# A change to a kernel

A Trainium2 kernel in raw Bass. Each change is traced through the code before it is run; then its result is given, and at the end why.

## The inputs

From the reference program:

~~~python
D_MODEL = 1024
BATCH = 1
SEQ = 256
DEPTH = 2
MEM_LEN = 256
GROUP_WIDTH = D_MODEL // 2
D_MIX = 3 * GROUP_WIDTH
MOBA_HEAD_DIM = 64
MOBA_HEADS = GROUP_WIDTH // MOBA_HEAD_DIM
MOBA_BLOCK = 256
MOBA_TOPK = 3
MOBA_Q_CHUNK = 16
HGRN_HEAD_DIM = 128
HGRN_HEADS = GROUP_WIDTH // HGRN_HEAD_DIM
HGRN_CHUNK = 64
MEM_HEAD_DIM = 128
MEM_HEADS = GROUP_WIDTH // MEM_HEAD_DIM
ROPE_THETA = 500000.0
ROPE_DIM = MOBA_HEAD_DIM // 4
NORM_EPS = 1e-6
IN_COLS = 3 * GROUP_WIDTH + 3 * GROUP_WIDTH + GROUP_WIDTH + D_MIX
CHUNK = 64
RMS_EPS = 1e-6
DN_HEADS = 4
DN_DK = 128
DN_DV = 128
DN_CONV = 4
DN_QKV = 2 * DN_HEADS * DN_DK + DN_HEADS * DN_DV
DN_VAL = DN_HEADS * DN_DV
RET_HEADS = 4
RET_DK = 128
RET_DV = 128
RET_QK = RET_HEADS * RET_DK
RET_VAL = RET_HEADS * RET_DV
ROPE_BASE = 10000.0
GN_EPS = 1e-5
POOL_WINDOWS = (2, 4, 8, 16)
POOL_GROUPS = 4
POOL_GROUP = 128
POOL_WIDTH = POOL_GROUPS * POOL_GROUP
N_BRANCH = 3
D_FF = -(-8 * D_MODEL // (3 * 256)) * 256
def setup_inputs(seed=0):
    out = dict(first_inputs(seed))
    for name, value in second_inputs(seed + 1).items():
        if name != "x":
            out[name + "_2"] = value
    return out
def setup_inputs(seed=0):
    import zlib
    import numpy as np
    out = dict(_drawn_inputs(seed))
    spreads = {}
    factors = {'moba_q_norm': 8.0,
     'moba_k_norm': 8.0,
     'hgrn_o_norm': 3.495,
     'mem_norm_g': 8.0,
     'mem_q_norm': 8.0,
     'mem_k_norm': 8.0,
     'hgrn_lb_logits': 3.122,
     'dn_out_norm_2': 3.759,
     'ret_out_norm_2': 3.28}
    for name, (base, spread) in spreads.items():
        noise = np.random.default_rng([zlib.crc32(name.encode()), seed]).standard_normal(out[name].shape)
        drawn = base * np.exp(spread * noise) if base else spread * noise
        out[name] = __import__('jax').numpy.asarray(drawn.astype(out[name].dtype))
    for name, factor in factors.items():
        out[name] = (out[name] * factor).astype(out[name].dtype)
    return out
~~~

## The kernel

This version passes the check below. Parts that the changes do not touch are left out, as marked.

~~~python
import numpy as np
import concourse.bass as bass
from concourse import mybir
import collections
from contextlib import ExitStack
P = 128
S = 256
TT = S // P
D = 1024
KD = D // P
DEPTH = 2
G = D // 2
MEM = 256
F32_COLS = 512
NH_A, DH_A = 8, 64
NH = 4
# ... lines 17 to 30 left out
CONST_AT = {}
_at = 0
for _n, _w in CONST_WIDTHS:
    CONST_AT[_n] = (_at, _w)
    _at += _w
CONST_COLS = _at
# ... lines 37 to 44 left out
def shape_constants():
# ... lines 46 to 50 left out
    upper = (i[:, None] <= i[None, :])
# ... lines 52 to 141 left out
SPLIT = SPLIT_A | RING_MIX | {f"B{l}.{g}" for l in range(DEPTH) for g in ["M0", "M1"] + [f"F{j}" for j in range(FF_G)] + ["E0", "E1"]}
# ... lines 143 to 167 left out
def mixer_program(nc, w, out):
    F = mybir.dt.float32
    FR = mybir.dt.float32r
# ... lines 171 to 174 left out
    with ctx:
        def sb(name, shape, dt=F):
            return ctx.enter_context(nc.sbuf_tensor(name, shape, dt))
        def sem(name):
            return ctx.enter_context(nc.semaphore(name))
        wt = sb("wt", [P, SLOTS, UNIT_K, F32_COLS])
        wt_byte = nc.sbuf_base - 4 * SLOTS * UNIT_K * F32_COLS
        ARENA = 38400
        arena = sb("arena", [P, ARENA])
        arena_byte = nc.sbuf_base - 4 * ARENA
        x = sb("x", [P, TT, D])
        hT = sb("hT", [P, TT, KD, P])
        hT_byte = nc.sbuf_base - 4 * TT * KD * P
        const = sb("const", [P, CONST_COLS])
        const_byte = nc.sbuf_base - 4 * CONST_COLS
        assert (const_byte - arena_byte) % (4 * LINE) == 0
        cols = sb("cols", [P, COL_A_ROWS + COL_B_ROWS])
        rot = sb("rot", [P, 2, 4, ROT])
        pos = sb("pos", [P, TT], mybir.dt.int32)
        small = sb("small", [P, 512])
        rs_in = sb("rs_in", [P, 40])
        rs_out = sb("rs_out", [P, 40])
        minus_half = sb("minus_half", [P, 32])
        g_qk = sb("g_qk", [P, DEPTH, 2, DH_A])
        a_log = sb("a_log", [P, DEPTH, NH])
# ... lines 200 to 205 stand in the diff
        ident, upper, ones = C("ident"), C("upper"), C("ones")
        level = C("level").rearrange("p (n i) -> p n i", n=len(LEVELS))
        band = C("band").rearrange("p (g b t) -> p g b t", g=4, b=3)
        early_turns = C("causal")[:, P:3 * P]
        upper_lower = const[:, CONST_AT["upper"][0]:CONST_AT["upper"][0] + 4 * P].rearrange("p (t i) -> p t i", t=2)[:, :, 0:P]
        lower = upper_lower[:, 1]
        assert CONST_AT["causal"][0] == CONST_AT["upper"][0] + 2 * P
        decay_c = C("ret_decay").rearrange("p (b h t) -> p b h t", b=2, h=NH)
        def region(at, *shape):
            n = int(np.prod(shape))
            assert at + n <= ARENA
            v = arena[:, at:at + n]
            if len(shape) == 1:
                return v
            names = "abcd"[:len(shape)]
            return v.rearrange(f"p ({' '.join(names)}) -> p {' '.join(names)}",
                               **{c: s for c, s in zip(names[:-1], shape[:-1])})
# ... lines 223 to 256 left out
        b_ml, b_kb, b_kt, b_wt, b_ss, b_vn, b_qd, b_eg = (take(1024), take(1024), take(512), take(512), take(512),
                                                          take(1024), take(512), take(512))
        b_rst, b_gr, b_gm, b_mh = take(1536), take(512), take(1024), take(1024)
        b_tmp, b_mx, b_pw, b_gf = take(1024), take(1024), take(512), take(1024)
        b_turn = take(512)
        assert at <= ARENA, at
        xT3, cT3 = region(b_x, 12, S), region(b_c, 12, S)
        conv = region(b_x, 12, S)
        kT, decT, atT = region(b_x + 1024, TT, NH, P), region(b_x + 2048, TT, NH, P), region(b_c + 2048, TT, NH, P)
# ... lines 266 to 272 stand in the diff
        ktl, wT_, ss_ = region(b_kt, NH, P), region(b_wt, NH, P), region(b_ss, NH, P)
        vn, qd, eg = region(b_vn, TT, NH, P), region(b_qd, NH, P), region(b_eg, NH, P)
        rst, rst_late = region(R2["K"], 2, NH, P), region(R2["Q"], NH, P)
        mx, t8 = region(R2["Q"], 4, S), region(R2["RK"], 8, P)
        g_mp, g_fp = region(b_e + 2048, D), region(b_gf, D)
        pw = region(b_pw, 4, P)
        late_turns = region(b_turn, 4 * P)
        def turn(n):
            v = early_turns[:, (n - 1) * P:n * P] if n < 3 else late_turns[:, (n - 3) * P:(n - 2) * P]
            return v[:, None, :].to_broadcast([P, NH, P])
        xs2 = region(b_e, TT, D)
        sq2 = region(b_e, 2048)
        sg = region(b_tmp, 2, 2, S)
# ... lines 286 to 291 stand in the diff
        mix_hi = [part(f"mix_hi{i}", [b_rst, b_gm][i], UNIT_K, F32_COLS) for i in range(MIX_HI)]
        mix_hT_hi = part("mix_hT_hi", b_tmp, TT, KD, P)
        mix_hT_rest = nc.alloc_sbuf_tensor_at("mix_hT_rest", [P, TT, KD, P], FR, offset=hT_byte)
        first_hi = [part("first_hi0", a_hi, UNIT_K, F32_COLS),
                    nc.alloc_sbuf_tensor_at("first_hi1", [P, UNIT_K, F32_COLS], FR, offset=const_byte + 4 * CONST_AT["cos"][0])]
        assert CONST_AT["ret_decay"][0] - CONST_AT["cos"][0] == UNIT_K * F32_COLS
        out_hi = [part(f"out_hi{i}", at_, UNIT_K, F32_COLS) for i, at_ in enumerate((a_qs, a_km))]
        mem_hi, mem_rest = part("mem_hi", a_PT, TT, KD, P), part("mem_rest", a_memT, TT, KD, P)
        first_hT_hi = part("first_hT_hi", R1["QH"], TT, KD, P)
        final_hi = part("final_hi", R1["QH"], UNIT_K, F32_COLS)
# ... lines 302 to 307 stand in the diff
        mres = region(R2["Q"], TT, D)
        po_hi, po_rest = part("po_hi", R2["K"], 4, S), part("po_rest", R2["PU"], 4, S)
        ret_hi, ret_rest = part("ret_hi", R2["RV"], TT, 4, P), part("ret_rest", R2["RQ"], TT, 4, P)
        dn_hi, dn_rest = part("dn_hi", R2["RG"], TT, 4, P), part("dn_rest", R2["Q"], TT, 4, P)
        sum_hi = [part(f"sum_hi{j}", R2[f"G{4 + j}"], TT, 4, P) for j in range(2)]
        sum_rest = [part(f"sum_rest{j}", R2[f"G{2 + j}"], TT, 4, P) for j in range(2)]
        staged_at = {"B0.RQ": (a_memh, a_memT), "B1.RQ": (R2["V"], R2["RQ"]), "B0.F0": (R2["RV"], R2["PU"]), "B1.F0": (R2["RV"], R2["PU"])}
        staged_raw = {at_: region(at_, UNIT_K, F32_COLS) for ats in staged_at.values() for at_ in ats}
        staged_rest = {at_: part(f"staged_rest{at_}", at_, UNIT_K, F32_COLS) for at_ in staged_raw}
# ... lines 317 to 326 left out
        gp = ctx.enter_context(nc.psum_tensor("gp", [P, 4, F32_COLS], F))
        mp = ctx.enter_context(nc.psum_tensor("mp", [P, 4, F32_COLS], F))
        loaded = {n: sem("loaded_" + n) for n in ("ident", "const", "const2", "gain0", "rows", "rows_b", "x", "mem0", "mem1", "gain1", "early", "late", "ba", "flips", "lower", "masks")}
# ... lines 330 to 342 left out
        def sig(name):
            if name not in named:
                named[name] = sem(name)
            return named[name]
# ... lines 347 to 350 left out
        def bank(step, *dims):
            v = mp[:, STEP_NO[step] % 4]
            if len(dims) == 2:
                n = dims[0] * dims[1]
                return v[:, 0:n].rearrange("p (a b) -> p a b", a=dims[0])
            return v[:, 0:dims[0]] if dims else v
# ... lines 357 to 455 left out
        def _(sp):
            sp.dma_start(const[:, 0:P], w["shape_constants"][:, 0:P]).then_inc(loaded["ident"], 16)
            for t in range(TT):
                sp.dma_start(region(a_S, TT, D)[:, t], w["mem"][0, t * P:(t + 1) * P, :]).then_inc(loaded[f"mem{t}"], 16)
# ... lines 460 to 462 left out
            for u in range(1, len(UNITS)):
                if u == 2:
                    sp.dma_start(x[:, :, :], w["x"][0].rearrange("(t p) d -> p t d", p=P)).then_inc(loaded["x"], 16)
                    for name, src in (("norm_g", "norm_g"), ("mix_pre", "mix_pre_norm_2"), ("ffn_pre", "ffn_pre_norm_2"),
                                      ("lb", "hgrn_lb_logits"), ("pool_scale", "pool_scale_2")):
                        r0, k = COL_A[name]
                        sp.dma_start(small[r0:r0 + DEPTH * k, 0:P], w[src].rearrange("l (k p) -> (l k) p", p=P)).then_inc(loaded["rows"], 16)
                    sp.dma_start(small[0:TAP_ROWS, P:2 * P], w["dn_conv_2"].rearrange("l w (k p) -> (l w k) p", p=P)).then_inc(loaded["rows_b"], 16)
                    for name, src in (("ret_g", "ret_out_norm_2"), ("do_g", "dn_out_norm_2"), ("mq_g", "mem_q_norm"), ("mk_g", "mem_k_norm"),
                                      ("ho_g", "hgrn_o_norm")):
                        r0, k = COL_B[name]
                        sp.dma_start(small[r0:r0 + DEPTH * k, P:2 * P], w[src].rearrange("l (k p) -> (l k) p", p=P)).then_inc(loaded["rows_b"], 16)
                if u == SLOTS + 1:
                    for c0, c1 in ((P, CONST_AT["cos"][0]), (CONST_AT["ret_decay"][0], CONST_AT["inv_freq"][0])):
                        sp.dma_start(const[:, c0:c1], w["shape_constants"][:, c0:c1]).then_inc(loaded["const"], 16)
                    c0 = LATER_AT["lower"][0]
                    sp.dma_start(flips, w["shape_constants"][:, c0:c0 + 2 * P]).then_inc(loaded["flips"], 16)
                    sp.dma_start(pos[:, :], w["positions"][0].rearrange("(t p) -> p t", p=P), allow_slow_non_contiguous=True).then_inc(loaded["gain1"], 16)
                    sp.dma_start(C("inv_freq"), w["shape_constants"][:, CONST_AT["inv_freq"][0]:CONST_COLS]).then_inc(loaded["gain1"], 16)
                    for l in range(DEPTH):
                        for dst, src in ((g_qk[:, l, 0], "moba_q_norm"), (g_qk[:, l, 1], "moba_k_norm"), (a_log[:, l], "dn_A_log_2"),
                                         (dt_bias[:, l], "dn_dt_bias_2")):
                            sp.dma_start(dst, w[src][l:l + 1].to_broadcast([P, dst.shape[1]])).then_inc(loaded["gain1"], 16)
                        sp.dma_start(w_ba[:, l], w["w_in_2"][l, :, BA_COL:BA_COL + 8].rearrange("(k p) n -> p k n", p=P)).then_inc(loaded["ba"], 16)
                if u in STAGED_UNITS:
# ... lines 488 to 494 left out
                    else:
                        sp.wait_ge(w_used, halves_until(last_unit(f"B{l - 1}.F{FF_G - 1}")))
                elif RING_AT[u] >= SLOTS:
                    sp.wait_ge(w_used, halves_until(RING_UNITS[RING_AT[u] - SLOTS]))
                if u == last_unit(f"A{DEPTH - 1}.O1") + SLOTS + 2:
                    c0 = LATER_AT["lower"][0]
                    sp.dma_start(lower, w["shape_constants"][:, c0:c0 + P]).then_inc(loaded["lower"], 16)
                if u == last_unit(f"A{DEPTH - 1}.O1") + 2 * SLOTS + 3:
                    c0 = LATER_AT["turn"][0]
                    for dst, c1 in ((early_turns, c0), (late_turns, c0 + 2 * P)):
                        sp.dma_start(dst, w["shape_constants"][:, c1:c1 + dst.shape[1]]).then_inc(loaded["masks"], 16)
                if u == last_unit(f"A{DEPTH - 1}.O1") + 2 * SLOTS + 2:
                    c0, c1 = CONST_AT["cos"][0], CONST_AT["ret_decay"][0]
                    sp.dma_start(const[:, c0:c1], w["shape_constants"][:, c0:c1]).then_inc(loaded["const2"], 16)
# ... lines 509 to 515 left out
        def _(pe):
            state = {"unit": 0, "step": 0}
            def begin(step, *waits):
                n = STEP_NO[step]
                assert n == state["step"], (step, STEPS[state["step"]])
                state["step"] += 1
                if n >= 4:
                    pe.wait_ge(step_read[n % 4], n // 4)
                for wait in waits:
                    pe.wait_ge(*wait)
            def end(ins):
                ins.then_inc(step_done, 1)
            def transposes(step, tiles, *waits):
                begin(step, *waits)
                for j, tile in enumerate(tiles):
                    last = nc.tensor.transpose(bank(step)[:, P * j:P * j + P], tile, ident)
                end(last)
            def split_part(n, t_range, tile_ready=None, terms=(0, 1, 2)):
# ... lines 534 to 542 left out
                if group in BY_COLUMN:
                    h_hi, h_rest = columns_of(group)
                    for k in range(k1, k1 + nk):
                        for c in range(4):
                            o = group_bank(group, c // 2)[:, S * (c % 2):S * (c % 2) + S]
                            for i, (a, b) in enumerate(((hi, h_hi), (hi, h_rest), (rest, h_hi))):
                                last = nc.tensor.matmul(o, a[:, k, P * c:P * c + P], b[:, :, k0 + k, :],
                                                        start=(k0 + k == 0 and c % 2 == 0 and i == 0),
                                                        stop=(k0 + k == KD - 1 and i == 2), skip_group_check=True)
                else:
                    for t in t_range:
                        if tile_ready is not None:
                            pe.wait_ge(*tile_ready(t))
                        for k in range(k1, k1 + nk):
                            kk = k0 + k
                            s_hi, s_rest = rows_of(group, kk, t)
                            for i in terms:
                                a, b = ((s_hi, hi), (s_hi, rest), (s_rest, hi))[i]
                                last = nc.tensor.matmul(group_bank(group, t), a, b[:, k, :],
# ... lines 562 to 575 left out
            def split_tail(count, between={}, signal=True, banks_of=None, rows=None):
                first = state["unit"]
                state["unit"] += count
                for t in range(TT):
                    for u in range(first, first + count):
# ... lines 581 to 594 left out
                        for n in range(parts_until(u - 1), parts_until(u)):
                            if (t, u - first, "halfway") in between and n > parts_until(u - 1):
                                between[t, u - first, "halfway"]()
                            last = split_part(n, (t,), terms=(2,) if rounded_first else (0, 1, 2))
                            if t == TT - 1:
                                last.then_inc(w_used, 1)
                        if t == 0 and signal and GROUPS[g][0][3:] in ("M0", "O0") and u == last_unit(GROUPS[g][0]):
                            last.then_inc(sig("first_half"), 1)
                    if t == 0 and signal:
                        last.then_inc(sig("first_tile"), 1)
# ... lines 605 to 629 left out
            pe.wait_ge(loaded["ident"], 16)
# ... lines 631 to 652 left out
            for l in range(DEPTH):
# ... lines 654 to 669 left out
                def hg_quad(step, keys, queries):
                    for h in range(NH):
                        last = nc.tensor.matmul(bank(step)[:, P * h:P * h + P], keys(h), queries(h), start=True, stop=True)
# ... lines 673 to 691 left out
                def mem_scores():
                    for h in range(NH):
                        begin(s(f"ms{h}"), read_out(s("kmT0")), read_out(s("kmT1")), read_out(s("qmT0")), read_out(s("qmT1")))
                        for t in range(TT):
                            last = nc.tensor.matmul(bank(s(f"ms{h}"), TT, MEM)[:, t, :].rearrange("p (a b) -> p a b", a=TT),
# ... lines 697 to 701 left out
                def mem_values():
                    for t in range(TT):
                        begin(s(f"om{t}"), *[read_out(s(f"mpt{h}")) for h in range(4)])
                        pe.wait_ge(group_read[GROUP_NO[s("VM")] % 2], GROUP_NO[s("VM")] // 2 + 1)
                        for h in range(NH):
                            for st in range(TT):
                                last = nc.tensor.matmul(bank(s(f"om{t}"))[:, P * h:P * h + P], mprT[:, h, 2 * t + st, :],
                                                        reg("A", "VM")[:, st, P * h:P * h + P], start=(st == 0), stop=(st == 1))
                        end(last)
                def hg_values():
                    for t in range(TT):
                        begin(s(f"hgo{t}"), read_out(s("hg0_0")), read_out(s("hg0_1")), read_out(s("hg8")), read_out(s("ihr")))
                        for h in range(NH):
# ... lines 715 to 717 left out
                            last = nc.tensor.matmul(o, hst[:, t, h, :], reg("A", "IH")[:, t, P * h:P * h + P], start=(t == 0), stop=True)
# ... lines 719 to 723 left out
                def attn_values():
                    for t in range(TT):
                        begin(s(f"oa{t}"), *[read_out(s(f"pt{h}")) for h in range(4, 8)])
                        pe.wait_ge(group_read[GROUP_NO[s("VA")] % 2], GROUP_NO[s("VA")] // 2 + 1)
                        for h in range(8):
                            for st in range(t + 1):
                                last = nc.tensor.matmul(bank(s(f"oa{t}"))[:, DH_A * h:DH_A * (h + 1)],
# ... lines 731 to 785 left out
            for l in range(DEPTH):
# ... lines 787 to 791 left out
                begin(s("ba"), (sig("ba_split"), 1))
                for k in range(KD):
                    for i, h_part in enumerate((mix_hT_hi, mix_hT_rest)):
                        last = nc.tensor.matmul(bank(s("ba"), TT, P)[0:16], w_ba_parts[:, l, k, :], h_part[:, :, k, :],
                                                start=(k == 0 and i == 0), stop=(k == KD - 1 and i == 1))
                end(last)
                split_units(s("Q"), 1)
                begin(s("bat"), read_out(s("ba")))
                for t in range(TT):
                    last = nc.tensor.transpose(bank(s("bat"))[:, 16 * t:16 * t + 16], ba_rows[0:16, P * t:P * t + P], ident[0:16, 0:16])
                end(last)
                split_units(s("Q"), 1)
                split_units(s("K"), 1)
                begin(s("cg"), (sig("gates_ready"), l + 1), (loaded["lower"], 16))
# ... lines 806 to 816 stand in the diff
                split_units(s("RV"), 2)
                split_units(s("PU"), 1)
                for j in range(3):
                    for t in range(TT):
                        transposes(s(f"bT{j}{t}"), [conv[:, 4 * j + q, t * P:t * P + P] for q in range(4)],
                                   (sig("conv_done"), 3 * l + j + 1))
                split_units(s("PU"), 1)
                split_units(s("RG"), 1)
# ... lines 825 to 827 left out
                for n in ("mm", "at"):
                    for t in range(TT):
                        begin(s(f"{n}{t}"), read_out(s(f"kT{t}")))
                        for h in range(NH):
                            k_t = kT[:, t, h, :]
                            right = conv[:, h, t * P:t * P + P] if n == "at" else k_t[:, ::-1] if t == 1 else k_t
                            last = nc.tensor.matmul(bank(s(f"{n}{t}"))[:, P * h:P * h + P], k_t, right, start=True, stop=True)
                        end(last)
                split_units(s("DZ"), 1)
                def quad(step, lhs, rhs, *waits):
                    begin(step, *waits)
                    for h in range(NH):
                        last = nc.tensor.matmul(bank(step)[:, P * h:P * h + P], lhs(h), rhs(h), start=True, stop=True)
                    end(last)
# ... lines 842 to 854 left out
                def retention_values():
                    for t in range(TT):
                        begin(s(f"ro{t}"), *[read_out(s(f"rs{i}")) for i in range(3)])
                        for h in range(NH):
# ... lines 859 to 861 left out
                            last = nc.tensor.matmul(o, (rst[:, 0, h, :], rst_late[:, h, :])[t], reg("B", "RV")[:, t, P * h:P * h + P],
                                                    start=(t == 0), stop=True)
                        end(last)
                def pool_means():
                    pu = reg("B", "PU")
                    for i in range(2):
                        begin(s(f"pm{i}"), (loaded["const2"], 16))
                        for q in range(2):
# ... lines 870 to 873 left out
                            last = nc.tensor.matmul(o[:, P:S], pu[:, 1, P * g:P * g + P], band[:, g, 2, :], start=False, stop=True)
                        end(last)
                def pool_mix():
                    for i in range(2):
                        begin(s(f"py{i}"), read_out(s(f"pm{i}")), (loaded["early"], 16 * (l + 1)))
                        for q in range(2):
                            last = nc.tensor.matmul(bank(s(f"py{i}"), 2, S)[:, q, :], pw[:, 2 * i + q, :], mx[:, 2 * i + q, :], start=True, stop=True)
# ... lines 881 to 918 left out
                for h in range(NH):
                    last = nc.tensor.matmul(bank(s("vn1"))[:, P * h:P * h + P], wT_[:, h, :], ss_[:, h, :], start=False, stop=(h == NH - 1),
# ... lines 921 to 927 left out
                for h in range(NH):
                    nc.tensor.matmul(bank(s("do1"))[:, P * h:P * h + P], qd[:, h, :], ss_[:, h, :], start=True, stop=False)
                    last = nc.tensor.matmul(bank(s("do1"))[:, P * h:P * h + P], atT[:, 1, h, :], vn[:, 1, h, :], start=False, stop=True)
# ... lines 931 to 971 left out
        def _(act):
# ... lines 973 to 1023 left out
            act.dma_start(small[0:16, 0:P], w["mem_norm_g"].rearrange("l (k p) -> (l k) p", p=P)).then_inc(loaded["gain0"], 16)
# ... lines 1025 to 1027 left out
            def square_memory(t):
                act.wait_ge(loaded[f"mem{t}"], 16)
# ... lines 1030 to 1045 left out
            for l in range(DEPTH):
# ... lines 1047 to 1083 left out
                if l == 0:
                    act.wait_ge(loaded["x"], 16)
# ... lines 1086 to 1197 left out
            for l in range(DEPTH):
# ... lines 1199 to 1251 left out
                nc.scalar.activation(small[:, 40:48], small[:, 40:48], ACT.Ln, bias=1.0).then_inc(sig("gate_parts"), 1)
# ... lines 1253 to 1277 left out
                act.dma_start(pw, w["pool_w_2"][l].rearrange("g c d -> c g d")).then_inc(loaded["early"], 16)
                act.dma_start(g_fp, w["ffn_post_norm_2"][l:l + 1].to_broadcast([P, D])).then_inc(loaded["late"], 16)
# ... lines 1280 to 1329 left out
                act.dma_start(g_mp, w["mix_post_norm_2"][l:l + 1].to_broadcast([P, D])).then_inc(loaded["late"], 16)
# ... lines 1331 to 1355 left out
                for j in range(FF_G):
# ... lines 1357 to 1359 left out
                    act.wait_ge(*summed(s(f"F{j}")))
# ... lines 1361 to 1374 left out
        def _(dve):
            chain = [0]
            def v(ins):
                chain[0] += 1
                ins.then_inc(v_chain, 1)
                dve.wait_ge(v_chain, chain[0])
# ... lines 1381 to 1383 left out
            def mul(o, i0, i1):
                return nc.vector.tensor_tensor(o, i0, i1, ALU.mult)
            def add(o, i0, i1):
                return nc.vector.tensor_tensor(o, i0, i1, ALU.add)
            def sub(o, i0, i1):
                return nc.vector.tensor_tensor(o, i0, i1, ALU.subtract)
            def ask(src, n, scale, eps, at=0):
                pow_widths.append((at, n))
                nc.vector.tensor_scalar(rs_in[:, at:at + n], src, scale, eps, ALU.mult, ALU.add).then_inc(pow_asked, 1)
# ... lines 1393 to 1400 left out
            def weight_rests(count):
                while halved[0] < count:
                    u, k, nk = PARTS[halved[0]]
                    dve.wait_ge(w_rounded, halved[0] + 1)
                    sub(rest_of(u)[:, k:k + nk, :], raw_of(u)[:, k:k + nk, :], rounded_part(u)[:, k:k + nk, :].bitcast(F))\
                        .then_inc(w_split, 1)
                    halved[0] += 1
            def over(v2, n, d):
                return v2[:, :, None].to_broadcast([P, n, d])
            def head_norm(vw, n, d, gain, scale, eps, tmp2):
# ... lines 1411 to 1413 left out
                v(mul(vw, vw, over(r, n, d)))
                if gain is not None:
                    v(mul(vw, vw, gain))
            def absolute(o, i):
                return nc.vector.scalar_tensor_tensor(o, i, -1.0, i, ALU.mult, ALU.max)
            def copy(o, i):
                return nc.vector.tensor_copy(o, i)
            nc.vector.memset(idle_rows[:, :].bitcast(F), 0.0).then_inc(sig("idle_rows"), 1)
            v(nc.vector.memset(minus_half[:, :], -0.5))
            dve.wait_ge(*computed("colM"))
            evac(copy(cols[:, 0:16], bank("colM", 16)), "colM")
            def gain_memory(t, q):
                dve.wait_ge(*computed(f"memT{2 * t + q}"))
                mul(mem_s[:, t, 4 * q:4 * q + 4, :], bank(f"memT{2 * t + q}", 4, P),
                    col("mem_norm_g", 0)[:, 4 * q:4 * q + 4][:, :, None].to_broadcast([P, 4, P])).then_inc(sig("mem_gained"), 1)
            def rest_of_memory(t, q):
                dve.wait_ge(sig("mem_rounded"), 2 * q + t + 1)
                sub(mem_rest[:, t, 4 * q:4 * q + 4, :], mem_s[:, t, 4 * q:4 * q + 4, :], mem_hi[:, t, 4 * q:4 * q + 4, :].bitcast(F))\
# ... lines 1432 to 1445 left out
            def rotation_angles():
                dve.wait_ge(loaded["ident"], 16)
                dve.wait_ge(loaded["gain1"], 16 * (2 + 4 * DEPTH))
# ... lines 1449 to 1451 left out
                v(nc.vector.tensor_scalar(pf, pos[:, :], 1.0, None, ALU.mult))
                v(mul(ang, pf[:, :, None].to_broadcast([P, 2, ROT]), C("inv_freq")[:, None, :].to_broadcast([P, 2, ROT])))
                v(nc.vector.tensor_scalar(tr, an, float(1 / (2 * np.pi)), ROUND_MAGIC, ALU.mult, ALU.add))
                v(nc.vector.tensor_scalar(tr, tr, ROUND_MAGIC, None, ALU.subtract))
                v(nc.vector.scalar_tensor_tensor(red, tr, -TWO_PI_PARTS[0], an, ALU.mult, ALU.add))
                v(nc.vector.scalar_tensor_tensor(red, tr, -TWO_PI_PARTS[1], red, ALU.mult, ALU.add))
                v(nc.vector.scalar_tensor_tensor(red, tr, -TWO_PI_PARTS[2], red, ALU.mult, ALU.add))
                v(nc.vector.tensor_scalar(red, red, 3.1415925, -3.1415925, ALU.min, ALU.max))
                v(nc.vector.scalar_tensor_tensor(co, red, -1.0, red, ALU.mult, ALU.min))
                nc.vector.tensor_scalar(co, co, float(np.pi / 2), None, ALU.add).then_inc(sig("angles"), 1)
            def zeros():
                dve.wait_ge(sig("rot_ready"), 1)
                v(copy(rot[:, :, 2:4, :], rot[:, :, 0:2, :]))
# ... lines 1465 to 1470 stand in the diff
                evac(mul(dst, bank(step, 4, P), src_gain[:, :, None].to_broadcast([P, 4, P])), step)
            def norm_tile(n, t, dst, meanwhile=None):
                dve.wait_ge(sig("x_sq"), 2 * n + t + 1)
                asked = ask(small[:, 360 + t:361 + t], 1, 1.0 / D, 1e-6)
                if meanwhile is not None:
                    meanwhile()
                r = given(asked)
                nc.vector.tensor_scalar(dst[:, t], x[:, t], r[:, 0:1], None, ALU.mult).then_inc(sig("x_normed"), 1)
            rows_split = [0]
            def h_rest(prefix, gain, t, hi, rest):
                for i in (2 * t, 2 * t + 1):
# ... lines 1482 to 1484 left out
                    for k in range(4):
                        c = 4 * (i % 2) + k
                        ins = nc.vector.scalar_tensor_tensor(rest[:, t, c, :], bank(st, 4, P)[:, k, :], gain[:, c:c + 1],
                                                             hi[:, t, c, :].bitcast(F), ALU.mult, ALU.subtract)
                    evac(ins, st)
            def next_rows(t, n, upcoming, rows_out):
# ... lines 1491 to 1498 left out
                if late_scale and t == 1:
                    dve.wait_ge(sig("x_sq"), 2 * n + TT)
                    r = given(ask(small[:, 360:362], TT, 1.0 / D, 1e-6))
                    copy(row_scale, r).then_inc(sig("x_normed"), TT)
            def scale_memory(l):
                for t in range(TT):
                    mul(mem_s[:, t], mem_hat[:, t], col("mem_norm_g", l)[:, :, None].to_broadcast([P, KD, P])).then_inc(sig("mem_gained"), 1)
            def memory_rests():
                for t in range(TT):
                    dve.wait_ge(sig("mem_rounded"), 4 + t + 1)
                    sub(mem_rest[:, t], mem_s[:, t], mem_hi[:, t].bitcast(F)).then_inc(sig("mem_scaled"), TT)
            for l in range(DEPTH):
# ... lines 1511 to 1516 left out
                if l == 0:
# ... lines 1518 to 1521 left out
                    evac(copy(cols[:, 16:COL_A_ROWS], bank("colA", COL_A_ROWS)[:, 16:COL_A_ROWS]), "colA")
                    dve.wait_ge(*computed("colB"))
                    evac(copy(cols[:, COL_A_ROWS:], bank("colB", COL_B_ROWS)), "colB")
# ... lines 1525 to 1534 left out
                for t in range(TT):
                    dve.wait_ge(sig("first_rounded"), TT * l + t + 1)
                    sub(first_hT_rest[:, t], hT[:, t], first_hT_hi[:, t].bitcast(F)).then_inc(sig("first_split"), 1)
                if l == 0:
                    r = rstd(small[:, 364:366], 2, 1.0 / D, 1e-6)
                    copy(small[:, 504:506], r).then_inc(sig("mem_rstd"), 1)
# ... lines 1541 to 1546 left out
                mul(km, km, over(given(asked), 8, P)).then_inc(sig("km_normed"), 1)
# ... lines 1548 to 1582 left out
                nc.vector.tensor_tensor_scan(cum.rearrange("p h s -> p (h s)"), restart, etmp.rearrange("p h s -> p (h s)"),
                                             0.0, ALU.mult, ALU.add).then_inc(sig("hg_factors"), 1)
                dve.wait_ge(sig("hg_factors"), 9 * l + 1)
                def diff(n):
                    m = 2 ** (n - 1)
                    ends = cum.rearrange("p h (c i) -> p h c i", i=64)[:, :, :, 63:64].rearrange("p h c o -> p h (c o)")
                    if n <= 6:
                        b = cum.rearrange("p h (b m) -> p (h b) m", m=2 * m)
                        dv = dtmp.rearrange("p h (b m) -> p (h b) m", m=2 * m)
                        sub(dv, b, b[:, :, m - 1:m].to_broadcast([P, 1024 // (2 * m), 2 * m])).then_inc(sig("hg_diff"), 1)
                    else:
                        c4 = cum.rearrange("p h (c i) -> p (h c) i", i=64)
                        d4 = dtmp.rearrange("p h (c i) -> p (h c) i", i=64)
                        if n == 7:
                            v(copy(d4[:, 1::2, :], c4[:, 1::2, :]))
                            sub(d4[:, 0::2, :], c4[:, 0::2, :], c4[:, 0::2, 63:64].to_broadcast([P, 8, 64])).then_inc(sig("hg_diff"), 1)
                        else:
# ... lines 1600 to 1606 left out
                            sub(d5[:, :, 0, :], c5[:, :, 0, :], two.to_broadcast([P, NH, 64])).then_inc(sig("hg_diff"), 1)
# ... lines 1608 to 1675 left out
                if l == 0:
                    dve.wait_ge(loaded["flips"], 16)
# ... lines 1678 to 1694 left out
                mul(qm, qm, over(given(asked), 8, P)).then_inc(sig("qm_normed"), 1)
# ... lines 1696 to 1703 left out
                for h in range(NH):
# ... lines 1705 to 1707 left out
                    nc.vector.tensor_scalar(mxv, mxv, P ** -0.5, None, ALU.mult).then_inc(sig("mem_max"), 1)
# ... lines 1709 to 1793 left out
            for l in range(DEPTH):
# ... lines 1795 to 1798 left out
                def add_result(names, gain, n, upcoming=(), rows_out=None):
# ... lines 1800 to 1813 left out
                    for t in range(TT):
# ... lines 1815 to 1828 left out
                        nc.vector.scalar_tensor_tensor(x[:, t], mres[:, t], r[:, 0:1], x[:, t], ALU.mult, ALU.add).then_inc(sig("x_tile"), 1)
# ... lines 1830 to 1835 left out
                def convolve(j):
                    dve.wait_ge(*group_in("QKV"[j]))
                    for d in (1, 2, 3):
                        if d > 1:
                            v(ins)
                        for k in range(4 * j, 4 * j + 4):
                            ins = nc.vector.scalar_tensor_tensor(cT3[:, k, d:], xT3[:, k, 0:S - d], taps[:, 3 - d, k:k + 1], cT3[:, k, d:],
                                                                 ALU.mult, ALU.add)
# ... lines 1844 to 1846 left out
                copy(ba_rows[0:16, 0:P], bank(s("ba"), S)[0:16, 0:P])
                evac(copy(ba_rows[0:16, P:S], bank(s("ba"), S)[0:16, S - 1:P - 1:-1]), s("ba"))
# ... lines 1849 to 1851 left out
                ba_rest = small[:, 112:128].rearrange("p (t h) -> p t h", t=2)
                v(copy(ba_rest, ba[:, :, 8:16]))
                v(add(small[:, 24:32].rearrange("p (t h) -> p t h", t=2), ba[:, :, 0:4], ba_rest[:, :, 0:4]))
                v(add(ba_rest[:, :, 4:8], ba_rest[:, :, 4:8], dt_bias[:, l][:, None, :].to_broadcast([P, 2, 4])))
                evac(add(small[:, 104:112].rearrange("p (t h) -> p t h", t=2), ba[:, :, 4:8], ba_rest[:, :, 4:8]), s("bat"))
                absolute(small[:, 32:40], small[:, 104:112]).then_inc(sig("ba_in"), 1)
                dve.wait_ge(sig("gate_parts"), l + 1)
# ... lines 1859 to 1866 stand in the diff
                dve.wait_ge(*computed(s("cg")))
                v(copy(small[:, 56:64], bank(s("cg"))[:, 0:8]))
                evac(sub(small[:, 64:72], bank(s("cg"))[:, 8:16], small[:, 56:64]), s("cg"))
                dve.wait_ge(*computed(s("gb0")))
                evac(sub(decay[:, 0], bank(s("gb0"), NH, P), over(small[:, 56:60], NH, P)), s("gb0"))
                dve.wait_ge(*computed(s("gb1")))
                v(sub(decay[:, 1], bank(s("gb1"), NH, P), over(small[:, 60:64], NH, P)))
                nc.vector.scalar_tensor_tensor(decay, decay, -1.0, decay, ALU.mult, ALU.min).then_inc(sig("decay_in"), 1)
# ... lines 1875 to 1887 left out
                mul(kv, kv, over(r[:, 8:16], 8, P)).then_inc(sig("dn_normed"), 1)
                v(nc.vector.tensor_scalar(q_scale, r[:, 0:8], P ** -0.5, None, ALU.mult))
                v(nc.vector.scalar_tensor_tensor(q_square, q_scale, 1.0 / P, q_scale, ALU.mult, ALU.mult))
# ... lines 1891 to 1894 left out
                v(mul(vv, vv, over(small[:, 16:24], 8, P)))
                dve.wait_ge(sig("decay_exp"), l + 1)
                v(mul(decay_b.rearrange("p t h i -> p (t h) i"), decay.rearrange("p t h i -> p (t h) i"), over(small[:, 16:24], 8, P)))
                v(mul(decT[:, 0], decay[:, 0], upper[:, None, :].to_broadcast([P, NH, P])))
                v(mul(decT[:, 1], decay[:, 1], lower[:, ::-1][:, None, :].to_broadcast([P, NH, P])))
                dve.wait_ge(*read_out(s("gb1")))
                v(mul(ktl, kv[:, 0:4, :], over(small[:, 88:92], NH, P)))
                v(mul(small[:, 152:156], small[:, 20:24], small[:, 84:88]))
                v(mul(kb, kv[:, 4:8, :], over(small[:, 152:156], NH, P)))
# ... lines 1904 to 1906 left out
                ident4 = ident[:, None, :].to_broadcast([P, NH, P])
                dve.wait_ge(loaded["masks"], 16 * 2)
                def level_parts(n):
                    return mul(ml, both_m, level[:, n, :][:, None, :].to_broadcast([P, NH, P]))
# ... lines 1911 to 1915 left out
                v(nc.vector.copy_predicated(both_m, upper.bitcast(mybir.dt.uint32)[:, None, :].to_broadcast([P, NH, P]), late_m[:, :, ::-1]))
# ... lines 1917 to 1921 left out
                v(sub(left_inv, ident4, ml))
# ... lines 1923 to 1925 left out
                evac(sub(both_inv, ident4, bank(s("mi"), NH, P)), s("mi"))
# ... lines 1927 to 1929 left out
                for n in range(len(LEVELS)):
# ... lines 1931 to 1935 left out
                    if n > 0:
# ... lines 1937 to 1942 left out
                        else:
                            for t in range(TT):
                                mul(invT[:, t], both_inv, upper_lower[:, t][:, None, :].to_broadcast([P, NH, P])).then_inc(sig("inverse"), 1)
                    if n < 6:
                        rests_until(18 + 2 * n)
                    if n == 0:
                        dve.wait_ge(loaded["const2"], 16)
# ... lines 1950 to 1967 left out
                    if n == 4:
# ... lines 1969 to 1974 left out
                        for i in range(2):
                            dve.wait_ge(sig("po_rounded"), 2 * l + i + 1)
                            for q in range(2):
                                ins = nc.vector.scalar_tensor_tensor(po_rest[:, 2 * i + q, :], bank(s(f"py{i}"), 2, S)[:, q, :],
# ... lines 1979 to 2010 left out
                for t in range(TT):
                    st = s(f"oT_r{t}")
                    dve.wait_ge(sig("ret_rounded"), 2 * l + t + 1)
                    for q in range(4):
                        ins = nc.vector.scalar_tensor_tensor(ret_rest[:, t, q, :], bank(st, 4, P)[:, q, :], col_b("ret_g", l)[:, q:q + 1],
# ... lines 2016 to 2049 left out
                dve.wait_ge(loaded["late"], 16 * 2 * (l + 1))
# ... lines 2051 to 2055 left out
                for j in range(FF_G):
# ... lines 2057 to 2063 left out
                    for t in range(TT):
                        ins = nc.vector.scalar_tensor_tensor(sg[:, j % 2, t], group_bank(n, t)[:, S:2 * S], row_scale[:, t:t + 1],
# ... lines 2066 to 2103 left out
~~~

## The check

Each version is built for the chip and then run in the instruction-level simulator with its race detector on. The run must end, and the outputs must be finite and agree with the reference within bounds. A version can fail by a data race, a semaphore race, a deadlock, NaN or inf, wrong values, a read of memory that it has not written, or a refusal by the build. The simulator fills memory that was never written with NaN and refuses most reads of bytes that still belong to an earlier tile.

## Change 1, to the kernel above

~~~diff
--- before.py
+++ after.py
@@ -200,6 +200,7 @@
         dt_bias = sb("dt_bias", [P, DEPTH, NH])
         w_ba = sb("w_ba", [P, DEPTH, KD, 8])
         w_ba_parts = sb("w_ba_parts", [P, DEPTH, KD, 16], FR)
+        gate_parts = sb("gate_parts", [P, 16], FR)
         def C(name):
             at, width = CONST_AT[name]
             return const[:, at:at + width]
@@ -266,7 +267,6 @@
         both_m, late_m = region(b_c + 1024, NH, P), region(b_c + 1536, NH, P)
         invT = region(b_e, TT, NH, P)
         both_inv, turned_inv, left_inv, yl = (region(b_e + 1024 + 512 * i, NH, P) for i in range(4))
-        gbc = region(b_ml, 8, P)
         ba_rows = region(b_e + 2048, S)
         decay = region(R2["G3"], TT, NH, P)
         ml, decay_b, kb = region(b_ml, NH, P), region(b_ml + 512, TT, NH, P), region(b_kb + 512, NH, P)
@@ -286,6 +286,7 @@
         def part(name, at, *shape):
             assert at + int(np.prod(shape)) <= ARENA
             return nc.alloc_sbuf_tensor_at(name, [P, *shape], FR, offset=arena_byte + 4 * at)
+        ones_r = nc.alloc_sbuf_tensor_at("ones_r", [P, P], FR, offset=const_byte + 4 * CONST_AT["ones"][0])
         idle_rows = part("idle_rows", a_o, F32_COLS)
         wt_rest = nc.alloc_sbuf_tensor_at("wt_rest", [P, SLOTS, UNIT_K, F32_COLS], FR, offset=wt_byte)
         wt_hi = [part(f"wt_hi{i}", [b_x + 2048, b_c + 1024, b_ml, b_kt][i], UNIT_K, F32_COLS) for i in range(SLOTS)]
@@ -302,6 +303,7 @@
         first_hT_rest = nc.alloc_sbuf_tensor_at("first_hT_rest", [P, TT, KD, P], FR, offset=hT_byte)
         gated_hi = [part(f"gated_hi{j}", R1[g], TT, 4, P) for j, g in enumerate(("QA", "VM", "QM"))]
         gated_rest = [part(f"gated_rest{j}", R1[f"Z{j}"], TT, 4, P) for j in range(3)]
+        gate_steps = part("gate_steps", b_ml, 2, TT, NH, P)
         hT_hi, hT_rest = part("hT_hi", R2["V"], TT, KD, P), part("hT_rest", R2["RQ"], TT, KD, P)
         hid_hi, hid_rest = part("hid_hi", R2["RV"], FF_G, 2, S), part("hid_rest", R2["RV"] + FF_G * 2 * S, FF_G, 2, S)
         assert R2["RV"] + 2 * FF_G * 2 * S <= b_x + 2048 and b_kt + 2048 <= b_qd
@@ -806,11 +808,11 @@
                 gcol = small[:, 0:8]
                 nc.tensor.matmul(bank(s("cg"))[:, 0:4], upper, gcol[:, 0:4], start=True, stop=True)
                 nc.tensor.matmul(bank(s("cg"))[:, 4:8], lower, gcol[:, 4:8], start=True, stop=True)
-                end(nc.tensor.matmul(bank(s("cg"))[:, 8:16], ones, gcol, start=True, stop=True))
-                for t in range(TT):
-                    begin(s(f"gb{t}"), (sig("gates_ready"), l + 1))
-                    for h in range(NH):
-                        last = nc.tensor.matmul(bank(s(f"gb{t}"))[:, P * h:P * h + P], gbc[:, NH * t + h, :], upper if t == 0 else lower[:, ::-1], start=True, stop=True)
+                end(nc.tensor.matmul(bank(s("cg"))[:, 8:16], ones_r[:, :].bitcast(F), gcol, start=True, stop=True))
+                for t in range(TT):
+                    begin(s(f"gb{t}"), (sig("gate_steps"), l + 1))
+                    for i in range(2):
+                        last = nc.tensor.matmul(bank(s(f"gb{t}"), NH, P), ones_r[:, :], gate_steps[:, i, t], start=(i == 0), stop=(i == 1))
                     end(last)
                 split_units(s("K"), 1)
                 split_units(s("V"), 2)
@@ -1465,6 +1467,7 @@
                 dve.wait_ge(loaded["const"], 16 * 2)
                 dve.wait_ge(loaded["ba"], 16 * DEPTH)
                 v(copy(w_ba_parts[:, :, :, 0:8], w_ba[:, :, :, :]))
+                v(nc.vector.memset(ones_r[:, :].bitcast(F), 1.0))
                 sub(w_ba_parts[:, :, :, 8:16], w_ba[:, :, :, :], w_ba_parts[:, :, :, 0:8].bitcast(F)).then_inc(sig("ba_split"), 1)
             def normed_T(step, src_gain, dst):
                 dve.wait_ge(*computed(step))
@@ -1859,8 +1862,19 @@
                 gates = small[:, 0:8]
                 gates2 = gates.rearrange("p (t h) -> p t h", t=2)
                 v(nc.vector.scalar_tensor_tensor(gates, small[:, 104:112], 0.0, small[:, 40:48], ALU.max, ALU.add))
-                v(nc.vector.scalar_tensor_tensor(gates2, gates2, -1.0, small[:, 48:52][:, None, :].to_broadcast([P, 2, 4]), ALU.mult, ALU.mult))
-                copy(gbc, gates[:, :, None].to_broadcast([P, 8, P])).then_inc(sig("gates_ready"), 1)
+                nc.vector.scalar_tensor_tensor(gates2, gates2, -1.0, small[:, 48:52][:, None, :].to_broadcast([P, 2, 4]), ALU.mult, ALU.mult)\
+                    .then_inc(sig("gates_ready"), 1)
+                dve.wait_ge(sig("gates_ready"), l + 1)
+                gate_hi = gate_parts[:, 0:8]
+                v(copy(gate_hi, gates))
+                v(sub(gate_parts[:, 8:16], gates, gate_hi.bitcast(F)))
+                dve.wait_ge(loaded["lower"], 16)
+                for i in range(2):
+                    values = gate_parts[:, 8 * i:8 * i + 8].bitcast(F).rearrange("p (t h) -> p t h", t=TT)
+                    for t in range(TT):
+                        steps = upper_lower[:, t] if t == 0 else upper_lower[:, t, ::-1]
+                        ins = mul(gate_steps[:, i, t], steps[:, None, :].to_broadcast([P, NH, P]), over(values[:, t], NH, P))
+                ins.then_inc(sig("gate_steps"), 1)
                 rests_until(7)
                 convolve(0)
                 rests_until(8)
~~~

### Trace

1. Hunks in diff order.
- A new SBUF tensor `gate_parts` [P, 16] float32r, 64 bytes per partition, allocated after `w_ba_parts`.
- `gbc` at `b_ml`, 1024 floats, is removed.
- `ones_r` [P, P] float32r aliases the `ones` columns of `const`.
- `gate_steps` [P, 2, TT, NH, P] float32r is placed at `b_ml`, 2048 floats.
- PE: the third `cg` matmul takes `ones_r` as F. Each `gb{t}` becomes two 512-column matmuls that wait on `sig("gate_steps")`.
- DVE: a memset of `ones_r` is added before the `ba_split` increment.
- DVE: `gates_ready` moves to the gate multiply. The hi part, the rest and four step products follow, and the last product increments `gate_steps`.

2. Allocation. `gate_parts` stands after `const`, so `(const_byte - arena_byte) % (4 * LINE)` is unchanged. The growth is 64 bytes. The names `gate_parts` and `gate_steps` each serve both a tensor and a semaphore. The kernel already has `part("idle_rows", ...)` beside `sig("idle_rows")`, so the pair of `gate_steps`, also made with `part`, builds.

3. Size of `gate_steps`: 2·2·4·128 = 2048 floats. `take(1024), take(1024)` give `b_ml` and `b_kb`, so, with the takes consecutive, the range ends exactly at the end of `b_kb`. The old `gbc` filled only `b_ml`, so the second half is newly touched there. The printed overlays are `ml` (b_ml, 512), `decay_b` (b_ml+512, 1024, ending at b_kb+512), `kb` (b_kb+512, 512) and `wt_hi[2]` at `b_ml`. With D = 1024, two units per group and the 2048 columns implied by `b_kt + 2048 <= b_qd`, UNIT_K is 4, and `wt_hi[2]` is the same 2048 floats.

4. Could DVE overwrite live data in `b_kb`? For l = 0 the earlier contents are weight parts in `wt_hi[2]`, read by PE before `ba`. DVE reaches the gates after `evac(add(...), s("bat"))`, hence after `bat`. The Trainium skill states that matmuls complete in program order on TensorE, so those reads are done. For l = 1, `kb`, `decay_b` and the weight parts of the previous layer were consumed before the new `ba`. A mixing unit rounded into `wt_hi[2]` around this point would also have met `gbc` in the first half of the slot. The rounding placement lines are left out; nothing printed puts such a unit there.

5. Could later writers hit `gate_steps` while PE still reads it? `decay_b`, `ml` and `kb` are written by DVE after `dve.wait_ge(*computed(s("gb0")))` and the same wait for `gb1`. Both `gb` steps signal on their last matmul through `end(last)`, so both reads are over. `convolve` between them writes `cT3`, which is elsewhere.

6. `ones_r` bytes. `upper_lower` spans upper to upper+4P, and causal starts at upper+2P. The exact column of `ones` is in the left-out widths. The later DMAs into `const` target `lower` (causal 0:P), `early_turns` (causal P:3P) and cos to ret_decay. All go to other named ranges, as long as `ones` lies before cos, between upper and causal. The memset follows `dve.wait_ge(loaded["const"], 16 * 2)`, the full count of the two const DMAs, so it is ordered after the load.

7. Is the memset ordered before PE's first read of `ones_r`? It is wrapped in `v`, which waits for its own completion; `sub(w_ba_parts...).then_inc(sig("ba_split"), 1)` comes next, and PE runs `begin(s("ba"), (sig("ba_split"), 1))` before `cg`. That holds for both layers, since the bytes stay 1.0. Does PE read the old `ones` earlier, beside the memset? The only printed use was `cg`, now changed; other lines are left out and cannot be judged. The memset through `.bitcast(F)` of a float32r tensor has the form already used for `idle_rows`.

8. DVE chain in the gates. The multiply increments `gates_ready` by one per layer, and `dve.wait_ge(sig("gates_ready"), l + 1)` follows: 1 at l = 0, 2 at l = 1, with a single incrementer. This replaces the old `v` wait, so `copy(gate_hi, gates)` reads finished values. `v` around the copy orders the subtraction, and `v` around the subtraction orders the four products. The same-engine read-after-write hazard that the Trainium skill describes is covered at each link.

9. The products: i = 0, t = 0 uses `upper_lower[:, 0]`; t = 1 uses `upper_lower[:, 1, ::-1]`, which is `lower[:, ::-1]`. The shapes are [P, 4, 128] on both inputs and output, and all operands start at partition 0. `lower` is reloaded by SP, and DVE now has `dve.wait_ge(loaded["lower"], 16)` before the products; `upper` is covered by the const load. Only the fourth product signals. The Trainium skill gives VectorE a strict FIFO with the next operation held until the pipe empties, so completion of the fourth covers the first three.

10. Can the new DVE wait on `lower` hang? SP issues that DMA at u = O1 + SLOTS + 2 after `w_used` for the ring unit four slots back. With SLOTS = 4 that is unit O1+2 at most, or an earlier one where staged units are skipped. DVE arrives having already seen `bat`, which stands after one `Q` unit on PE. The remaining question is whether the rest of unit O1+2 was supplied before this wait, because `rests_until(7)` comes after it. A target of 7 at this point implies earlier targets that cover the first units, but those lines are left out. PE itself waits on `lower` at `cg`, and the load needs neither `cg` nor `gb`. No cycle appears in the printed lines.

11. PE. `ones_r` and `gate_steps[:, i, t]` are both float32r, K = 128, 4·128 = 512 output columns, one bank. `bank(step, NH, P)` matches [P, 4, 128]; the `ba` step already uses a three-dimensional output and moving operand. i = 0 has start, which clears and overwrites the whole bank across all quadrants; i = 1 accumulates and stops. `begin` still waits for `step_read` before reuse. The `gates_ready` wait dropped from `gb` is implied by `gate_steps`, incremented later. For `cg`, `.bitcast(F)` keeps both operands F, and its begin keeps `gates_ready` and `lower`.

12. Values. Old: sum over k of gate[k]·steps[k, n], repeated on every output row by the broadcast stationary operand. New: ones times gate[k]·steps[k, n], the same sum on every row. Since steps hold 0 or 1, the products add no error. The hi part is already rounded to float32r and the rest restores the bits lost, so the sum of two passes loses only the rounding of the small rest. That is the splitting used for `w_ba_parts`.

13. Weighing. No certain fault was found. The riskiest access is the write of `gate_steps` into `b_kb`, closed ahead by the `bat` dependency and behind by the waits on `gb0` and `gb1`. The residual doubt is hidden readers of `ones` or `b_kb`, and the earlier `rests_until` targets. The forecast is a pass.

Verdict before the run: it passes the check (chance of passing: 80 in 100).

### Result

The version passed the check. It also gave the right result on a Trainium2 chip.

## Why change 1 passed

A near version read memory that it had not written, or went out of bounds:

~~~text
RuntimeError: Attempt to read data for sbuf tensor const (id: 10) accessed memory that's potentially conflicting with
  - ones_r_49 (line 289, 
~~~

From that version to this one:

~~~diff
--- before.py
+++ after.py
@@ -809,5 +809,5 @@
                 nc.tensor.matmul(bank(s("cg"))[:, 0:4], upper, gcol[:, 0:4], start=True, stop=True)
                 nc.tensor.matmul(bank(s("cg"))[:, 4:8], lower, gcol[:, 4:8], start=True, stop=True)
-                end(nc.tensor.matmul(bank(s("cg"))[:, 8:16], ones, gcol, start=True, stop=True))
+                end(nc.tensor.matmul(bank(s("cg"))[:, 8:16], ones_r[:, :].bitcast(F), gcol, start=True, stop=True))
                 for t in range(TT):
                     begin(s(f"gb{t}"), (sig("gate_steps"), l + 1))
@@ -1468,5 +1468,5 @@
                 dve.wait_ge(loaded["ba"], 16 * DEPTH)
                 v(copy(w_ba_parts[:, :, :, 0:8], w_ba[:, :, :, :]))
-                v(copy(ones_r[:, :], ones))
+                v(nc.vector.memset(ones_r[:, :].bitcast(F), 1.0))
                 sub(w_ba_parts[:, :, :, 8:16], w_ba[:, :, :, :], w_ba_parts[:, :, :, 0:8].bitcast(F)).then_inc(sig("ba_split"), 1)
             def normed_T(step, src_gain, dst):
~~~

The easiest break is the second name on old bytes. `ones_r` is allocated at `const_byte + 4 * CONST_AT["ones"][0]`, so it shares its bytes with the `ones` columns of `const`. Once DVE writes them as `ones_r`, the bytes belong to `ones_r`, and the simulator refuses a read through `const`. That ownership rule comes from the check and the message, not from the Trainium skill.

The near version wrote `v(copy(ones_r[:, :], ones))`, yet its third `cg` matmul still took `ones`. The message names the pair of tensors, a read of `const` conflicting with `ones_r`, but no instruction. The refused read is likely that matmul.

The passing version removes both reads: `nc.vector.memset(ones_r[:, :].bitcast(F), 1.0)` has no source, and `cg` reads `ones_r[:, :].bitcast(F)`. The `gb` matmuls use `ones_r` too. Order also holds: the memset follows `dve.wait_ge(loaded["const"], 16 * 2)` and its `v` wait precedes the `ba_split` increment, which PE awaits at `ba`, before `cg`.

In the kernel before the change there was no `ones_r`, so `cg` read `ones` under its only name. In the near version the bytes should hold 1.0 under either name, so harm on a chip is not expected; no chip run of that version is shown.

The trace in hindsight. The forecast was right. Steps 1, 6 and 7 decided most: they found the alias, the load before the memset and the wait before PE. Step 7 asked about old reads of `ones` only as a timing question, and step 11 treated the `cg` edit as a matter of dtype. Neither said that a read through `const` after the write is refused, which the near version shows.

Step 9 is false in "the next operation held until the pipe empties": by the Trainium skill's model a Vector instruction is held on a start-quadrant mismatch, and all these operands start in quadrant 0, so it need not be held.

Step 4 rested on left-out rounding lines, step 10 on left-out `rests_until` targets. The result settles both for this run, and the doubt about hidden readers of `ones`.

To carry over. When a change gives existing SBUF bytes a second tensor name and writes them under it, check that every read after that write uses the new name, until the bytes are written again under the old one, even where the value is unchanged.
